# A change to a kernel

A Trainium2 kernel in raw Bass. Each change is traced through the code before it is run; then its result is given, and at the end why.

## The inputs

From the reference program:

~~~python
D_MODEL = 1024
BATCH = 1
SEQ = 256
DEPTH = 2
GRID_W = 64
CTX_LEN = 256
HEAD_DIM = 64
A_HEADS = 6
A_KV_HEADS = 2
A_GROUP = A_HEADS // A_KV_HEADS
WINDOW = 128
B_HEADS = 4
B_NOPE = 64
B_ROPE = 32
B_V = 64
B_Q_LORA = 256
B_KV_LORA = 128
C_HEADS = 6
C_KV_HEADS = 2
C_GROUP = C_HEADS // C_KV_HEADS
Q_BLOCK = 128
N_EXPERTS = 16
EXPERT_FF = 1024
CAPACITY_FACTOR = 2
N_BRANCHES = 3
ROPE_THETA = 10000.0
LN_EPS = 1e-5
RMS_EPS = 1e-6
ALPHA = (2 * DEPTH) ** 0.25
BETA = (8 * DEPTH) ** -0.25
A_SCALE = HEAD_DIM ** -0.5
B_SCALE = (B_NOPE + B_ROPE) ** -0.5
C_SCALE = HEAD_DIM ** -0.5
A_Q_W = A_HEADS * HEAD_DIM
A_KV_W = A_KV_HEADS * HEAD_DIM
C_Q_W = C_HEADS * HEAD_DIM
C_KV_W = C_KV_HEADS * HEAD_DIM
B_O_W = B_HEADS * B_V
IN_SIZES = (A_Q_W, A_KV_W, A_KV_W, B_Q_LORA, B_KV_LORA, B_ROPE, C_Q_W, C_KV_W, C_KV_W, N_BRANCHES * D_MODEL)
IN_W = sum(IN_SIZES)
BRANCH_W = A_Q_W + B_O_W + C_Q_W
kernel_name = "hybrid_diffusion_prefix_trunk"
def setup_inputs(seed: int = 0) -> dict:
    key = jax.random.key(seed)
    ks = jax.random.split(key, 24)
    nrm = lambda k, shape, scale: jax.random.normal(k, shape, jnp.float32) * scale
    gain = lambda k, shape: 1.0 + 0.02 * jax.random.normal(k, shape, jnp.float32)
    L = DEPTH
    return {
        "x": nrm(ks[0], (BATCH, SEQ, D_MODEL), 1.0),
        "c": nrm(ks[1], (BATCH, D_MODEL), 1.0),
        "ctx": nrm(ks[2], (BATCH, CTX_LEN, D_MODEL), 1.0),
        "c_ctx": nrm(ks[3], (D_MODEL,), 1.0),
        "w_ada": nrm(ks[4], (L, D_MODEL, 6 * D_MODEL), 0.5 * D_MODEL ** -0.5),
        "b_ada": nrm(ks[5], (L, 6 * D_MODEL), 0.01),
        "w_in": nrm(ks[6], (L, D_MODEL, IN_W), D_MODEL ** -0.5),
        "a_sink": nrm(ks[7], (L, A_HEADS), 0.5),
        "b_q_norm": gain(ks[8], (L, B_Q_LORA)),
        "b_kv_norm": gain(ks[9], (L, B_KV_LORA)),
        "b_w_uq": nrm(ks[10], (L, B_Q_LORA, B_HEADS * (B_NOPE + B_ROPE)), B_Q_LORA ** -0.5),
        "b_w_ukv": nrm(ks[11], (L, B_KV_LORA, B_HEADS * (B_NOPE + B_V)), B_KV_LORA ** -0.5),
        "c_q_norm": gain(ks[12], (L, HEAD_DIM)),
        "c_k_norm": gain(ks[13], (L, HEAD_DIM)),
        "w_branch": nrm(ks[14], (L, BRANCH_W, D_MODEL), A_Q_W ** -0.5),
        "w_out": nrm(ks[15], (L, D_MODEL, D_MODEL), BETA * D_MODEL ** -0.5),
        "ln1_g": gain(ks[16], (L, D_MODEL)),
        "ln1_b": nrm(ks[17], (L, D_MODEL), 0.01),
        "w_router": nrm(ks[18], (L, D_MODEL, N_EXPERTS), D_MODEL ** -0.5),
        "w_gate": nrm(ks[19], (L, N_EXPERTS, D_MODEL, EXPERT_FF), D_MODEL ** -0.5),
        "w_up": nrm(ks[20], (L, N_EXPERTS, D_MODEL, EXPERT_FF), D_MODEL ** -0.5),
        "w_down": nrm(ks[21], (L, N_EXPERTS, EXPERT_FF, D_MODEL), BETA * EXPERT_FF ** -0.5),
        "ln2_g": gain(ks[22], (L, D_MODEL)),
        "ln2_b": nrm(ks[23], (L, D_MODEL), 0.01),
    }
def setup_inputs(seed=0):
    import zlib
    import numpy as np
    out = dict(_drawn_inputs(seed))
    spreads = {}
    factors = {'ctx': 6.727,
     'c_ctx': 2.87,
     'b_ada': 8.0,
     'a_sink': 64.0,
     'b_q_norm': 8.0,
     'b_kv_norm': 8.0,
     'b_w_uq': 8.0,
     'b_w_ukv': 3.611,
     'c_q_norm': 8.0,
     'c_k_norm': 8.0,
     'ln1_b': 3.912,
     'ln2_b': 4.062}
    for name, (base, spread) in spreads.items():
        noise = np.random.default_rng([zlib.crc32(name.encode()), seed]).standard_normal(out[name].shape)
        drawn = base * np.exp(spread * noise) if base else spread * noise
        out[name] = __import__('jax').numpy.asarray(drawn.astype(out[name].dtype))
    for name, factor in factors.items():
        out[name] = (out[name] * factor).astype(out[name].dtype)
    return out
~~~

## The kernel

This version passes the check below. Parts that the changes do not touch are left out, as marked.

~~~python
import concourse.bass as bass
from concourse import mybir
from contextlib import ExitStack
F32 = mybir.dt.float32
F32R = mybir.dt.float32r
BF16 = mybir.dt.bfloat16
ALU = mybir.AluOpType
ACT = mybir.ActivationFunctionType
AX = mybir.AxisListType.X
P = 128
D = 1024
KT = D // P
DEPTH = 2
HD = 64
HEADS_A, HEADS_B = 6, 4
QK_B, ROPE_B = 96, 32
EXPERTS, CAP = 16, 32
ALPHA = (2 * DEPTH) ** 0.25
SCALE_AC, SCALE_B = HD ** -0.5, QK_B ** -0.5
LN_EPS, RMS_EPS = 1e-5, 1e-6
RING, SLOT = 9, 2048
ADA_BANK, TURN_BANK = 7, 6
GATE_COL = 1696
CHUNKS = {0: [(0, 512)], 1: [(512, 512)], 2: [(1056, 512)], 3: [(1024, 32), (1568, 128)]}
BRANCH_TILES = [(0, 3), (3, 5), (5, 8)]
SH1, SC1, G1, SH2, SC2, G2 = range(6)
C_ID, C_MASK, C_ROPE, C_IOTA, C_ALL = 0, 128, 384, 768, 800
QKV_STEPS = [("P", 1, 0), ("P", 1, 1), ("N", 0), ("P", 1, 2), ("N", 1), ("P", 1, 3), ("N", 2), ("P", 3, 0), ("N", 3),
             ("P", 3, 1), ("U", 0), ("P", 3, 2), ("U", 1), ("TB", 0), ("P", 3, 3), ("U", 2), ("TB", 1), ("P", 0, 0),
             ("U", 3), ("TB", 2), ("P", 0, 1), ("TB", 3), ("TA", 0), ("P", 0, 2), ("TA", 1), ("P", 0, 3), ("TA", 2),
             ("P", 2, 0), ("TA", 3), ("P", 2, 1), ("TC", 0), ("P", 2, 2), ("TC", 1), ("P", 2, 3), ("TC", 2)]
LAST_TURN, LAST_TURN_AT = [("TC", 3)], 2
# ... lines 33 to 37 left out
EARLY_SPLITS_AT = (24, 28)
# ... lines 39 to 45 left out
EXTRAS = [("A", 8192), ("A", 10240), ("B", 0), ("B", 2048), ("A", 2048), ("A", 4096), ("A", 6144), ("X", 0)]
# ... lines 47 to 52 left out
PAIRS = [("A", 0), ("A", 1), ("A", 2), ("B", 0), ("B", 2), ("C", 0), ("C", 1), ("C", 2)]
def head_at(j, h):
    br, first = PAIRS[j]
    return first + (h if br == "B" else 3 * h)
def trunk(nc, x, c, ctx_in, c_ctx, w_ada, b_ada, w_in, a_sink, b_q_norm, b_kv_norm, b_w_uq, b_w_ukv, c_q_norm,
          c_k_norm, w_branch, w_out, ln1_g, ln1_b, w_router, w_gate, w_up, w_down, ln2_g, ln2_b, consts, out):
    es = ExitStack()
    with es:
        def sb(name, shape):
            return es.enter_context(nc.sbuf_tensor(name, shape, F32))
        def sem(name):
            return es.enter_context(nc.semaphore(name))
        arena = nc.sbuf_base + (-nc.sbuf_base) % 64
        sizes = {"ring": RING * SLOT, "X": 4 * D, "hT": KT * 512, "A": 13312, "B": 4096, "PR": 4096, "W": 4096}
        sb("arena", [P, sum(sizes.values()) + 16])
        place, at = {}, arena
# ... lines 69 to 74 left out
        X = fixed("X", [P, 4, D])
        hT = fixed("hT", [P, KT, 512])
        A = fixed("A", [P, 13312])
        B = fixed("B", [P, 4096])
        PR = fixed("PR", [P, 4096])
        W = fixed("W", [P, 4096])
        ring_r = fixed("ring_r", [P, RING, SLOT], F32R, "ring")
        h_hi = fixed("h_hi", [P, KT, 512], F32R, "A", 4096)
        h_lo = fixed("h_lo", [P, KT, 512], F32R, "hT")
        o_hi = fixed("o_hi", [P, KT, 512], F32R, "A", 8192)
        o_lo = fixed("o_lo", [P, KT, 512], F32R, "B")
        narrow_hi = fixed("narrow_hi", [P, KT, 256], F32R, "A")
# ... lines 87 to 89 left out
        bias_cols = sb("bias_cols", [P, 48 * DEPTH])
# ... lines 91 to 98 left out
        small = sb("small", [P, 96])
# ... lines 100 to 103 left out
        ident16 = es.enter_context(nc.sbuf_tensor("ident16", [P, P], BF16))
        mask16 = es.enter_context(nc.sbuf_tensor("mask16", [P, 2, P], BF16))
        psum = es.enter_context(nc.psum_tensor("psum", [P, 8, 512], F32))
# ... lines 107 to 119 left out
        qT = {"A": part(A, 0, 3, 512), "C": part(A, 3072, 3, 512), "B": part(A, 6144, 4, 512)}
        kT = {"A": part(A, 8192, 512), "C": part(A, 8704, 512), "B": part(A, 9216, 4, 512)}
# ... lines 122 to 130 left out
        def chosen_rows(l, lo, hi, k, i):
            m = CAP * len(streams(l))
            groups = A[:, KT * m * lo:KT * m * hi].rearrange("p (g k e m) -> p g k e m", k=KT, e=4, m=m)
# ... lines 134 to 155 left out
        prob = part(PR, 0, 4, 512)
        pT = part(W, 0, 4, 1024)
# ... lines 158 to 194 left out
        masks_ready = sem("masks_ready")
        max_ready = sem("max_ready")
        prob_ready = sem("prob_ready")
# ... lines 198 to 216 left out
        groups = {}
        fills, drains = [0] * 8, [0] * 8
        turn = [0]
# ... lines 220 to 225 left out
        splits = [[] for _ in range(DEPTH)]
        def filled(eng, key):
            b, n, _ = groups[key]
            eng.wait_ge(bank_filled[b], n)
            return b
        def drained(eng, key):
            b, _, n = groups[key]
            eng.wait_ge(bank_drained[b], n)
        def second(eng, key):
            b, _, n = groups[key]
# ... lines 236 to 239 left out
        def pair_cols(k):
            return slice(256 * (k // 2) + k % 2, 256 * (k // 2) + 256, 2)
        def streams(l):
            return [0, 1] if l < DEPTH - 1 else [1]
        def tiles(l):
            return [t for s in streams(l) for t in (2 * s, 2 * s + 1)]
        def first_tile(l):
            return sum(len(tiles(i)) for i in range(l))
        def gather_cut(l, part):
            lo, hi = GATHERS[part]
            w = CAP * (hi - lo)
            return CAP * lo, w, 512 // (w * len(streams(l))) if part else 2
# ... lines 252 to 258 left out
        def split_order(l):
            f = first_splits(l)
            out = []
            for s in range(6):
                before = list(range(EARLY_SPLITS, f)) if s == 0 else []
                after = []
                if s < 5:
                    before += [f + 3 * s, f + 3 * s + 1]
                    after = [f + 3 * s + 2]
                else:
                    before += out_splits(l, 0)
# ... lines 270 to 278 stand in the diff
        for n in range(8 * len(ADA_LATER)):
            at = n if n < QKV_TURNS else QKV_TURNS + (n - QKV_TURNS) * 9 // 4
            which = ADA_LATER[n // 8]
            ada_due.setdefault(at, {})["products"] = which + (n % 8,)
            if n % 8 == 7:
                ada_due.setdefault(at, {})["move"] = which
                ada_due.setdefault(at + 2, {})["turn"] = which
                if which[1] == 2:
                    ada_due.setdefault(at + 4, {})["rows"] = which[0]
        def row_tiles(l):
            M = CAP * len(streams(l))
            return [(n, n * M + i * CAP, s) for n in range(P // M) for i, s in enumerate(streams(l))]
        @block.tensor
        def _(pe):
            def begin(key, takers=1, bank=None):
                b = turn[0] % 6 if bank is None else bank
                if bank is None:
                    turn[0] += 1
                if drains[b]:
                    pe.wait_ge(bank_drained[b], drains[b])
                fills[b] += 1
                drains[b] += takers
                groups[key] = (b, fills[b], drains[b])
                return b
            def end(ins, b):
                ins.then_inc(bank_filled[b], 1)
                return (bank_filled[b], fills[b])
# ... lines 306 to 321 left out
            def load(src, *shape, slot=None, after=None):
# ... lines 323 to 328 left out
                else:
                    home, at = EXTRAS[s - RING]
                    pieces[n] = part({"A": A, "B": B}[home], at, *shape)
# ... lines 332 to 335 left out
            def filled_event(key):
                b, n, _ = groups[key]
# ... lines 338 to 347 left out
            def may_hold(l, slot, what, e):
                name, last = UNTIL[l].get(slot, ("into", EXPERTS + 1))
                step = 2 * e if what != "down" else 2 * e + 3
# ... lines 351 to 396 left out
            def mm(o, a, b, start=True, stop=True):
                return nc.tensor.matmul(o, a, b, start=start, stop=stop, skip_group_check=True)
# ... lines 399 to 425 left out
            def first_turn(q):
                drained(pe, ("ada", 0, "first", q))
# ... lines 428 to 432 left out
            def first_half(t, w):
                b = begin(("P", 0, 1, t), takers=2, bank=t)
                drained(pe, ("hT", 0, t, 0))
# ... lines 436 to 438 left out
            def ada_turn(l, third):
                drained(pe, ("ada", l, third))
# ... lines 441 to 460 left out
            def transposes(key, sources, rows=P, takers=1, bank=None):
                b = begin(key, takers, bank)
                for i, s in enumerate(sources):
                    ins = nc.tensor.transpose(psum[0:rows, b, i * P:(i + 1) * P], s, ident)
                end(ins, b)
            def x_transposes(name, l, t, halves=(0, 1), bank=None):
                for j in halves:
                    transposes((name, l, t, j), [X[:, t, k * P:(k + 1) * P] for k in range(4 * j, 4 * j + 4)], bank=bank)
            def qkv(l, steps):
                held, turns = None, 0
                for step in steps:
                    kind, t = step[0], step[-1]
                    cut = l == DEPTH - 1 and t < 2
# ... lines 474 to 476 left out
                    if kind == "P":
                        ch = step[1]
                        width = sum(w for _, w in CHUNKS[ch])
# ... lines 480 to 482 left out
                        if second_half:
                            b = groups["P", l, ch, t][0]
                        else:
                            b = begin(("P", l, ch, t), takers=2 if ch != 0 else 1)
                        lo = 384 if cut and ch in (0, 2) else 0
                        if ch == 1:
                            drained(pe, ("hT", l, t, 0))
                            drained(pe, ("hT", l, t, 1))
                        k_first = KT // 2 if second_half else 0
                        for k in range(k_first, KT):
# ... lines 493 to 498 left out
                            ins = mm(o, hT[:, k, t * P:(t + 1) * P], w, k == 0, k == KT - 1)
                        event = end(ins, b)
                        if t == 3:
                            for n, _ in held:
# ... lines 503 to 509 left out
                    if kind == "U":
                        drained(pe, ("N", l, t))
                        if t == 0:
                            pe.wait_ge(proj_par_in, 64 * (l + 1))
                        if not cut:
                            b = begin(("UQ", l, t))
                            for j in (0, 1):
                                ins = mm(psum[:, b, 0:384], cqT[:, j, t * P:(t + 1) * P], uq[:, j, :], j == 0, j == 1)
                            end(ins, b)
                        b = begin(("UKV", l, t), takers=2)
                        end(mm(psum[:, b, :], cqT[:, 2, t * P:(t + 1) * P], ukv), b)
                    if kind == "TB":
                        pe.wait_ge(qkb_ready, 4 * l + t + 1)
                        kb = kbn[:, t % 2, :].rearrange("p (h d) -> p h d", h=4)
                        qb = qbn[:, t % 2, :].rearrange("p (h d) -> p h d", h=4)
                        if not cut:
                            transposes(("TBq", l, t), [qb[:, h, :] for h in range(4)], rows=QK_B)
                        transposes(("TBk", l, t), [kb[:, h, :] for h in range(4)], rows=QK_B)
                    if kind in ("TA", "TC"):
# ... lines 529 to 573 stand in the diff
                        br, h0 = PAIRS[j]
                        for k in range(nk):
                            for h in (0, 1):
                                col = HD * (h0 + h if br == "B" else h)
                                p = pT[:, (2 * j + h) % 4, :].rearrange("p (k q) -> p k q", q=256)
                                ins = mm(psum[HD * h:HD * h + HD, b, 0:256], V[br][:, k, col:col + HD], p[:, k, :],
                                         k == 0, k == nk - 1)
                        end(ins, b)
                return step
            def mm3(o, a_hi, a_lo, b_hi, b_lo, first, last):
                mm(o, a_hi, b_hi, first, False)
                mm(o, a_hi, b_lo, False, False)
                return mm(o, a_lo, b_hi, False, last)
            def gates(l):
# ... lines 588 to 595 left out
                sets = [(n, br) for n in (0, 1) for br in range(3)]
                def gate_pieces(n, br):
                    at = GATE_COL + br * D + n * 512
                    return [split_piece(l, [w_in[l, 512 * h:512 * h + 512, at:at + 512]], 4, 512) for h in (0, 1)]
                def branch_rows(n, br):
                    lo, hi = (P * k for k in BRANCH_TILES[br])
                    m = w_branch[l, lo:hi, n * 512:n * 512 + 512]
                    if br == 1:
                        return [m]
                    return tuple((slice(HD * g, HD * g + HD), m[192 * g:192 * g + 192, :].rearrange("(k p) n -> p k n", p=HD))
                                 for g in (0, 1))
                for n, br in sets:
                    lo_k, hi_k = BRANCH_TILES[br]
                    if (n, br) == (0, 0):
                        wg = gate_pieces(n, br)
                        for t in ts:
                            h_split[t] = split_rows(l, hT, h_hi, h_lo, t)
                    else:
                        wg = gate_pieces(n, br)
                    wb = split_piece(l, branch_rows(n, br), hi_k - lo_k, 512)
                    if (n, br) == (0, 0):
# ... lines 617 to 619 left out
                    for h in (0, 1):
                        number, m, w_hi, w_lo = wg[h]
                        for t in ts:
                            cols = slice(t * P, (t + 1) * P)
                            if h == 0:
                                banks[t] = (begin(("G", l, n, br, t)), )
# ... lines 626 to 631 left out
                            if h == 1:
                                event = end(ins, b)
# ... lines 634 to 650 left out
            def project_and_route(l):
                ts = tiles(l)
                last = len(ts) - 1
                R = EXPERTS * len(streams(l))
# ... lines 655 to 658 left out
                scores = begin(("R", l), bank=TURN_BANK)
                def turn(i):
# ... lines 661 to 664 left out
                def product(i, n):
                    t = ts[i]
                    if n == 0:
                        drained(pe, ("M", l, t, 0))
                        drained(pe, ("M", l, t, 1))
# ... lines 670 to 673 left out
                    for k in range(KT):
                        _, _, w_hi, w_lo = wo[n][k // 4]
# ... lines 676 to 686 left out
                def score(i):
# ... lines 688 to 691 left out
                    for k in range(KT):
                        if k % 4 == 0:
                            drained(pe, ("h2T", l, t, k // 4))
# ... lines 695 to 727 left out
            def choose(l):
                R = EXPERTS * len(streams(l))
# ... lines 730 to 738 left out
            def experts(l):
# ... lines 740 to 742 left out
                def into(e):
# ... lines 744 to 747 left out
                    for part, (lo, _) in enumerate(GATHERS):
                        if e == lo and part:
                            for k0 in range(0, KT, gather_cut(l, part)[2]):
                                drained(pe, ("XS", l, part, k0))
                    for kp in range(4):
                        if e == 0:
                            if kp < 3:
                                gather_rows(l, 0, 2 * kp + 2)
                            drained(pe, ("XS", l, 0, 2 * kp))
# ... lines 757 to 770 left out
                def down(e):
                    drained(pe, ("HT", l, e))
# ... lines 773 to 812 left out
                def scattered_in(half):
                    for h in range(4 * half, 4 * half + 4):
                        drained(pe, ("OT", l, h))
# ... lines 816 to 852 left out
            b = begin("c", bank=ADA_BANK)
            end(nc.tensor.transpose(psum[:, b, 0:2 * KT], cin[:, :], ident[0:2 * KT, 0:2 * KT]), b)
            pe.wait_ge(bias_in, 32)
            b = begin("bias", bank=TURN_BANK)
            end(nc.tensor.transpose(psum[:, b, 0:48 * DEPTH], bias_rows[:, :], ident[0:48 * DEPTH, 0:48 * DEPTH]), b)
# ... lines 858 to 861 left out
            for t in (0, 1):
                x_transposes("hT", 0, t, (0, ), bank=FIRST_BANKS[t])
# ... lines 864 to 868 left out
            for t in (2, 3):
                x_transposes("hT", 0, t, (0, ), bank=FIRST_BANKS[t - 2])
# ... lines 871 to 875 left out
            for t in (0, 1):
                x_transposes("hT", 0, t, (1, ), bank=FIRST_BANKS[t])
            first_turn(1)
            free(n, first_half(3, first_in))
            for t in (2, 3):
                x_transposes("hT", 0, t, (1, ), bank=FIRST_BANKS[t - 2])
# ... lines 882 to 889 stand in the diff
                experts(l)
                close_slots()
        @block.sync
        def _(sp):
            sp.dma_start(ident, consts[:, C_ID:C_ID + P]).then_inc(consts_in, 16)
            for dst, src, n, after in stream:
# ... lines 896 to 903 left out
                if isinstance(src, tuple):
                    for where, rows in src:
                        sp.dma_start(dst[where], rows).then_inc(landed, 16)
# ... lines 907 to 921 left out
            for i, t in enumerate(tiles(DEPTH - 1)):
                sp.wait_ge(x_ready, 2 * first_tile(DEPTH) - len(tiles(DEPTH - 1)) + i + 1)
                sp.dma_start(out[0, i * P:(i + 1) * P, :], X[:, t, :]).then_inc(out_stored, 16)
            sp.wait_ge(out_stored, 16 * len(tiles(DEPTH - 1)))
        @block.gpsimd
        def _(pool):
# ... lines 928 to 933 left out
            def store_rows(l):
                drained(pool, ("adaR", l))
# ... lines 936 to 938 left out
            def norm_par(l, second):
# ... lines 940 to 947 left out
                w = D * CAP * len(streams(l)) // P
                at = 0
                for n in range(D // w):
                    for s in streams(l):
# ... lines 952 to 979 left out
        def _(act):
# ... lines 981 to 986 left out
            def run(ins):
                steps[0] += 1
                ins.then_inc(act_step, 1)
# ... lines 990 to 1003 left out
            def ada_hook(step):
# ... lines 1005 to 1007 left out
                if "rows" in due:
                    b = filled(act, ("adaR", due["rows"]))
                    if due["rows"]:
                        act.wait_ge(mod_stored, 16 * due["rows"])
# ... lines 1012 to 1025 left out
            def qkv(l, steps):
                turns = 0
                for step in steps:
# ... lines 1029 to 1042 left out
                    if kind == "P" and step[1] == 1:
# ... lines 1044 to 1046 left out
                        if cut:
                            run(nc.scalar.activation(sq[:, 0:128], psum[:, b, 384:512], ACT.Square,
                                                     accum_out=small[:, 1:2]))
                            nc.scalar.copy(V["A"][:, t, :], psum[:, b, 0:P]).then_inc(bank_drained[b], 1)
                            settle()
                            nc.scalar.activation(small[:, 3:4], small[:, 1:2], ACT.Sqrt, bias=eps[:, 1:2],
                                                 scale=1.0 / 128).then_inc(root_ready, 1)
                            continue
                        nc.scalar.copy(V["A"][:, t, :], psum[:, b, 0:P])
                        run(nc.scalar.activation(sq[:, 0:256], psum[:, b, 128:384], ACT.Square,
                                                 accum_out=small[:, 0:1]))
                        settle()
                        nc.scalar.activation(sq[:, 0:128], psum[:, b, 384:512], ACT.Square,
                                             accum_out=small[:, 1:2]).then_inc(bank_drained[b], 1)
                        run(nc.scalar.activation(small[:, 2:3], small[:, 0:1], ACT.Sqrt, bias=eps[:, 1:2],
                                                 scale=1.0 / 256))
                        settle()
                        nc.scalar.activation(small[:, 3:4], small[:, 1:2], ACT.Sqrt, bias=eps[:, 1:2],
                                             scale=1.0 / 128).then_inc(root_ready, 1)
                    if kind == "P" and step[1] == 3:
                        b = filled(act, ("P", l, 3, t))
                        nc.scalar.copy(V["C"][:, t, :], psum[:, b, 32:160]).then_inc(bank_drained[b], 1)
                    if kind == "P" and step[1] == 2:
# ... lines 1070 to 1075 left out
                        nc.scalar.activation(small[:, 12 + lo // 64:20], small[:, 4 + lo // 64:12], ACT.Sqrt,
                                             bias=eps[:, 1:2], scale=1.0 / HD).then_inc(root_ready, 1)
                    if kind == "N":
                        b = filled(act, ("N", l, t))
                        first = 2 if cut else 0
                        nc.scalar.copy(cqT[:, first:3, cols],
                                       psum[:, b, 0:P * (3 - first)].rearrange("p (j q) -> p j q", q=P)) \
                            .then_inc(bank_drained[b], 1)
                    if kind == "U":
                        b = filled(act, ("UKV", l, t))
                        nc.scalar.copy(V["B"][:, t, :].rearrange("p (h d) -> p h d", h=4),
                                       psum[:, b, :].rearrange("p (h d) -> p h d", h=4)[:, :, HD:]) \
                            .then_inc(bank_drained[b], 1)
                    if kind == "TB":
                        if not cut:
                            b = filled(act, ("TBq", l, t))
                            nc.scalar.mul(qT["B"][0:QK_B, :, cols],
                                          psum[0:QK_B, b, :].rearrange("p (h q) -> p h q", h=4), SCALE_B) \
                                .then_inc(bank_drained[b], 1)
                        b = filled(act, ("TBk", l, t))
                        nc.scalar.copy(kT["B"][0:QK_B, :, cols], psum[0:QK_B, b, :].rearrange("p (h q) -> p h q", h=4)) \
                            .then_inc(bank_drained[b], 1)
                    if kind in ("TA", "TC"):
                        if not cut:
                            b = filled(act, (kind + "r", l, t))
                            nc.scalar.mul(qT[kind[1]][:, :, cols],
                                          psum[:, b, 0:384].rearrange("p (h q) -> p h q", h=3), SCALE_AC)
                            nc.scalar.copy(kT[kind[1]][:, cols], psum[:, b, 384:512]).then_inc(bank_drained[b], 1)
# ... lines 1104 to 1149 stand in the diff
                if where:
                    n, m = where
                    act.wait_ge(slot_filled[slot_of[n]], counts[n])
                    if prior[m] is not None:
                        act.wait_ge(*freed[prior[m]])
                nc.scalar.copy(hi, src).then_inc(split_high, 1)
            def norm_root(n):
                act.wait_ge(var_ready, n)
                nc.scalar.activation(small[:, 43:44], small[:, 42:43], ACT.Sqrt, bias=eps[:, 0:1]) \
                    .then_inc(std_ready, 1)
            step = QKV_TURNS
            first_move(0)
            act.wait_ge(mod_cols, 1)
            for t in range(4):
                modulated("hT", 0, t, SC1, SH1)
            first_move(1)
            act.dma_start(cst[:, C_MASK:C_ALL], consts[:, C_MASK:C_ALL]).then_inc(tables_in, 16)
            for l in range(DEPTH):
                n_gates = 6 * first_tile(l)
# ... lines 1169 to 1176 stand in the diff
                        high(l, i)
                    for t in tiles(l):
                        b = filled(act, ("G", l, n, br, t))
                        i = n_gates
                        n_gates += 1
                        if i >= 4:
# ... lines 1183 to 1185 left out
                    for i in after:
                        high(l, i)
                ts = tiles(l)
                for i, t in enumerate(ts):
# ... lines 1190 to 1193 left out
                    if i in (1, len(ts) - 1):
                        for o in out_splits(l, 1) if len(ts) == 2 else out_splits(l, 1)[i // 3:i // 3 + 1]:
                            high(l, o)
# ... lines 1197 to 1203 left out
                scores = affn[:, :, 0:EXPERTS * len(streams(l))]
                nc.scalar.activation(scores, scores, ACT.Exp).then_inc(aff_exp, 1)
                M = CAP * len(streams(l))
                def gathered(part):
                    lo, w, per = gather_cut(l, part)
                    for k0 in range(0, KT, per):
                        b = filled(act, ("XS", l, part, k0))
                        at = 0
                        for k in range(k0, k0 + per):
                            for i, s in enumerate(streams(l)):
# ... lines 1214 to 1246 left out
        def _(dve):
            steps = [0]
            V_ = nc.vector
            def run(ins):
                steps[0] += 1
                ins.then_inc(dve_step, 1)
                dve.wait_ge(dve_step, steps[0])
# ... lines 1254 to 1322 left out
            def qkv(l, steps):
                turns = 0
                for step in steps:
# ... lines 1326 to 1334 left out
                    if kind == "P" and step[1] == 1:
# ... lines 1336 to 1341 left out
                        first = 1 if cut else 0
# ... lines 1343 to 1353 left out
                    if kind == "P" and step[1] == 3:
                        b = second(dve, ("P", l, 3, t))
                        if l == 0 and t == 2:
                            dve.wait_ge(tables_in, 16)
                            V_.tensor_copy(ident16[:, :], ident)
                            V_.tensor_copy(mask16[:, :, :], cst[:, C_MASK:C_ROPE].rearrange("p (q k) -> p q k", q=2)) \
                                .then_inc(masks_ready, 1)
# ... lines 1361 to 1365 left out
                    if kind == "U":
# ... lines 1367 to 1370 left out
                        if not cut:
# ... lines 1372 to 1375 left out
                            else:
                                V_.tensor_copy(qb[:, :, 0:HD], src[:, :, 0:HD])
                                run(V_.tensor_copy(xg[:, 0:128].rearrange("p (h d) -> p h d", h=4), src[:, :, HD:]))
                                rope(t, xg[:, 0:128], [(qb[:, :, HD:], lambda v: v[:, 0:128].rearrange(
# ... lines 1380 to 1382 left out
                        V_.tensor_copy(kb[:, :, 0:HD],
                                       psum[:, b, :].rearrange("p (h d) -> p h d", h=4)[:, :, 0:HD]) \
                            .then_inc(bank_drained[b], 1)
                        drained(dve, ("P", l, 3, t))
                        V_.tensor_copy(kb[:, :, HD:], krr[:, t, :].unsqueeze(1).to_broadcast([P, 4, ROPE_B])) \
                            .then_inc(qkb_ready, 1)
                    if kind == "P" and step[1] == 0:
# ... lines 1390 to 1399 left out
                    if kind == "P" and step[1] == 2:
# ... lines 1401 to 1403 left out
                        V_.tensor_reduce(small[:, 4 + h0:12],
                                         sq[:, 64 * h0:512].rearrange("p (h d) -> p h d", d=HD), AX, ALU.add) \
                            .then_inc(sumsq_ready, 1)
                        dve.wait_ge(root_ready, 8 * l + 4 + t + 1)
                        run(V_.reciprocal(small[:, 32 + h0:40], small[:, 12 + h0:20]))
                        nh = 8 - h0
                        run(V_.tensor_tensor(xg[:, 64 * h0:512].rearrange("p (h d) -> p h d", d=HD),
                                             psum[:, b, 64 * h0:512].rearrange("p (h d) -> p h d", d=HD),
                                             small[:, 32 + h0:40].unsqueeze(2).to_broadcast([P, nh, HD]), ALU.mult))
# ... lines 1413 to 1417 left out
                        g6 = gain_q.unsqueeze(1).to_broadcast([P, 6, HD])
                        g2 = gain_k.unsqueeze(1).to_broadcast([P, 2, HD])
                        k2 = xg[:, 384:512].rearrange("p (h d) -> p h d", d=HD)
                        if t < 2:
                            if not cut:
                                V_.tensor_tensor(paired(i), by_group(xg),
                                                 gain_q.unsqueeze(1).unsqueeze(1).to_broadcast([P, 2, 3, HD]), ALU.mult)
                            V_.tensor_tensor(knat[:, i, :].rearrange("p (h d) -> p h d", d=HD), k2, g2, ALU.mult) \
                                .then_inc(qk_ready, 1)
                        else:
                            q6 = xg[:, 0:384].rearrange("p (h d) -> p h d", d=HD)
                            V_.tensor_tensor(q6, q6, g6, ALU.mult)
# ... lines 1430 to 1464 stand in the diff
                if n:
                    dve.wait_ge(std_ready, n)
                V_.bn_aggr(small[:, 41:43], stats[:, t, :, :].rearrange("p a b -> p (a b)")).then_inc(var_ready, 1)
                dve.wait_ge(std_ready, n + 1)
                run(V_.reciprocal(small[:, 46:47], small[:, 43:44]))
                run(V_.scalar_tensor_tensor(xt, xt, small[:, 41:42], norm_g, ALU.subtract, ALU.mult))
                run(V_.scalar_tensor_tensor(X[:, t, :], xt, small[:, 46:47], norm_b, ALU.mult, ALU.add))
                mark(x_ready)
            def low(l, i):
                src, _, lo, hi_read, _ = splits[l][i]
# ... lines 1475 to 1483 left out
            def residual(l, t, n):
# ... lines 1485 to 1488 left out
                drained(dve, ("Y", l, t, n))
                run(V_.scalar_tensor_tensor(xh, xh, ALPHA, half, ALU.mult, ALU.add))
                run(V_.bn_stats(stats[:, t, n, :], xh))
            def affinity(l):
                n = len(streams(l))
                b = filled(dve, ("R", l))
                scores = psum[:, b, 0:2 * EXPERTS * n].rearrange("p (i s e) -> p i s e", i=2, s=n)
                a = affn[:, :, 0:EXPERTS * n].rearrange("p i (s e) -> p i s e", s=n)
                peak = small[:, 48:48 + 2 * n].rearrange("p (i s) -> p i s", i=2)
                total = small[:, 52:52 + 2 * n].rearrange("p (i s) -> p i s", i=2)
                run(V_.tensor_reduce(peak, scores, AX, ALU.max))
                V_.tensor_tensor(a, scores, peak.unsqueeze(3).to_broadcast([P, 2, n, EXPERTS]), ALU.subtract) \
# ... lines 1501 to 1503 left out
                run(V_.tensor_reduce(total, a, AX, ALU.add))
                run(V_.reciprocal(total, total))
                run(V_.tensor_tensor(a, a, total.unsqueeze(3).to_broadcast([P, 2, n, EXPERTS]), ALU.mult))
            def route(l):
                S0 = streams(l)[0]
                R = EXPERTS * len(streams(l))
# ... lines 1510 to 1556 left out
            def experts(l):
                M = CAP * len(streams(l))
# ... lines 1559 to 1566 left out
                def normalized(i, t):
                    for n in (0, 1):
                        run(V_.bn_stats(stats[:, t, n, :], X[:, t, 512 * n:512 * n + 512]))
                    layer_norm(l, t, 2 * first_tile(l) + len(tiles(l)) + i, X[:, t, :])
                def scatter(g):
                    if G == 4:
                        for n in range(G):
                            add_rows(("SC", l, g, n), slice(2, 4), slice(Wd * n, Wd * n + Wd))
                        if g == 4:
                            for n in range(G):
                                drained(dve, ("SC", l, g, n))
# ... lines 1578 to 1580 left out
                    for i, t in enumerate((0, 1, 2, 3) if g == 4 else (0, 2, 1, 3)):
                        for n in range(G):
                            add_rows(("SC", l, g, t, n), slice(t, t + 1), slice(Wd * n, Wd * n + Wd))
                        if g == 4:
                            for n in range(G):
                                drained(dve, ("SC", l, g, t, n))
                            normalized(i, t)
                for e in range(EXPERTS + 1):
                    if e < EXPERTS:
                        b = filled(dve, ("HU", l, e))
                        drained(dve, ("HG", l, e))
# ... lines 1592 to 1596 left out
                    if e == RAISE_AT:
                        last = len(GATHERS) - 1
                        filled(dve, ("XS", l, last, KT - gather_cut(l, last)[2]))
                        for t in tiles(l):
                            run(V_.tensor_scalar(X[:, t, :], X[:, t, :], ALPHA, None, ALU.mult))
# ... lines 1602 to 1611 left out
            V_.tensor_copy(bias_cols[:, :], psum[:, b, 0:48 * DEPTH]).then_inc(bank_drained[b], 1)
            drained(dve, "bias")
            first_columns(0)
            first_columns(1)
            for t in range(4):
                modulated("hT", 0, t, SC1, SH1)
            step = QKV_TURNS
            for l in range(DEPTH):
                qkv(l, DVE_FIRST + QKV_NEXT if l else QKV_STEPS)
                dve.wait_ge(sink_in, 16 * (l + 1))
# ... lines 1622 to 1629 stand in the diff
                for (before, after), (n, br) in zip(split_order(l), [(n, br) for n in (0, 1) for br in range(3)]):
                    for i in before:
                        low(l, i)
                    for t in tiles(l):
                        b = filled(dve, ("BR", l, n, br, t))
                        drained(dve, ("G", l, n, br, t))
# ... lines 1636 to 1638 left out
                        V_.tensor_tensor(dst if br == 0 else gtmp, sg[:, i % 4, :], psum[:, b, :], ALU.mult) \
                            .then_inc(gate_used, 1)
                        mark(bank_drained[b])
                        if br:
                            dve.wait_ge(gate_used, i + 1)
                            run(V_.tensor_tensor(dst, dst, gtmp, ALU.add))
                            if br == 2 and n == 1:
# ... lines 1646 to 1663 left out
        at = C_ROPE + 192 * q
# ... lines 1665 to 1691 left out
~~~

## The check

Each version is built for the chip and then run in the instruction-level simulator with its race detector on. The run must end, and the outputs must be finite and agree with the reference within bounds. A version can fail by a data race, a semaphore race, a deadlock, NaN or inf, wrong values, a read of memory that it has not written, or a refusal by the build. The simulator fills memory that was never written with NaN and refuses most reads of bytes that still belong to an earlier tile. The race detector takes semaphore waits and drains, with what follows from them, as order. Queue order serves between TensorE's matmuls and transposes, except in the row-tile case below; on another engine it does not order a compute instruction's write after an earlier compute instruction's read, whatever the distance. It also counts as data races, when nothing orders them, two engines on one PSUM bank and 32-partition quadrant, reads included; two matmuls from different row tiles of one tiling mode into one bank and quadrant; and two Pool instructions in which different Q7 cores both read or both write the same 16 partitions, the cores being counted from each operand's start partition. A wait on an engine's compute instruction covers its earlier compute instructions. Most reads of SBUF or PSUM bytes last written under another tensor's name are refused, padding included.

## Change 1, to the kernel above

~~~diff
--- before.py
+++ after.py
@@ -270,9 +270,15 @@
                 out.append((before, after))
             return out
         def units(l, s):
-            return [(4 * j + 2 * q + h, j, h, q) for j in range(8) for q in (0, 1) for h in (0, 1)]
-        def unit_base(l, s):
-            return 32 * (2 * l + s) if l == 0 else 64
+            return [(s, 4 * j + 2 * q + h, j, h, q) for j in range(8) for q in (0, 1) for h in (0, 1)]
+        def all_units(l):
+            return [unit for s in streams(l) for unit in units(l, s)]
+        def unit_before(l, i, back):
+            s, u = all_units(l)[i - back][0:2]
+            return "T", l, s, u
+        def pair_before(l, i, back):
+            s, _, j = all_units(l)[i - 4 * back][0:3]
+            return "O", l, s, j
         ADA_LATER = [(0, 1), (0, 2), (1, 0), (1, 1), (1, 2)]
         QKV_TURNS = 16
         ada_due = {}
@@ -529,45 +535,49 @@
                         pe.wait_ge(qk_ready, 8 * l + t + 1 + 4 * (kind == "TC"))
                         q = [] if cut else [qn[:, t % 2, P * r:P * r + P] for r in range(3)]
                         transposes((kind + "r", l, t), q + [knat[:, t % 2, :]])
-            def attention(l, s, step):
-                nk = 2 if s == 0 else 4
-                us = units(l, s)
+            def scores(l, pair):
+                for s, u, j, h, q in pair:
+                    br, first = PAIRS[j]
+                    t, nk = 2 * s + q, 4 if s else 2
+                    b = begin(("S", l, s, u))
+                    if br == "B":
+                        mm_in = qT["B"][0:QK_B, first + h, t * P:(t + 1) * P], kT["B"][0:QK_B, first + h, 0:nk * P]
+                    else:
+                        rows = slice(HD * h, HD * h + HD)
+                        mm_in = qT[br][rows, first, t * P:(t + 1) * P], kT[br][rows, 0:nk * P]
+                    if u % 4 == 0 and (j == 0 or PAIRS[j - 1][0] != br):
+                        for tt in range(4):
+                            drained(pe, (f"T{br}k" if br == "B" else f"T{br}r", l, tt))
+                            if br == "B" and not (l == DEPTH - 1 and tt < 2):
+                                drained(pe, ("TBq", l, tt))
+                    masked = br == "A" and s == 1
+                    ins = mm(psum[:, b, 0:nk * P], *mm_in, True, not masked)
+                    if not masked:
+                        end(ins, b)
+                for s, u, j, h, q in pair:
+                    if PAIRS[j][0] == "A" and s == 1:
+                        pe.wait_ge(masks_ready, 1)
+                        b = groups["S", l, s, u][0]
+                        at = 256 + P * (1 - q)
+                        end(mm(psum[:, b, at:at + P], ident16[:, :], mask16[:, q, :], False, True), b)
+            def attention(l, step):
+                us = all_units(l)
+                scores(l, us[0:2])
                 for i in range(len(us) + 5):
-                    if s == streams(l)[0] and i == LAST_TURN_AT:
+                    if i == LAST_TURN_AT:
                         qkv(l, LAST_TURN)
-                    for u, j, h, q in us[i:i + 2] if i % 2 == 0 else ():
-                        br, first = PAIRS[j]
-                        t = 2 * s + q
-                        b = begin(("S", l, s, u))
-                        if br == "B":
-                            mm_in = qT["B"][0:QK_B, first + h, t * P:(t + 1) * P], kT["B"][0:QK_B, first + h, 0:nk * P]
-                        else:
-                            rows = slice(HD * h, HD * h + HD)
-                            mm_in = qT[br][rows, first, t * P:(t + 1) * P], kT[br][rows, 0:nk * P]
-                        if u % 4 == 0 and (j == 0 or PAIRS[j - 1][0] != br):
-                            for tt in range(4):
-                                drained(pe, (f"T{br}k" if br == "B" else f"T{br}r", l, tt))
-                                if br == "B" and not (l == DEPTH - 1 and tt < 2):
-                                    drained(pe, ("TBq", l, tt))
-                        masked = br == "A" and s == 1
-                        ins = mm(psum[:, b, 0:nk * P], *mm_in, True, not masked)
-                        if not masked:
-                            end(ins, b)
-                    for u, j, h, q in us[i:i + 2] if i % 2 == 0 and s == 1 else ():
-                        if PAIRS[j][0] == "A":
-                            pe.wait_ge(masks_ready, 1)
-                            b = groups["S", l, s, u][0]
-                            at = 256 + P * (1 - q)
-                            end(mm(psum[:, b, at:at + P], ident16[:, :], mask16[:, q, :], False, True), b)
+                    if i % 2 == 0:
+                        scores(l, us[i + 2:i + 4])
                     if l == 0:
                         ada_hook(step)
                     step += 1
                     if 3 <= i < len(us) + 3:
-                        u = us[i - 3][0]
-                        pe.wait_ge(prob_ready, unit_base(l, s) + u + 1)
-                        transposes(("T", l, s, u), [prob[:, u % 4, k * P:(k + 1) * P] for k in range(nk)])
-                    if i >= 5 and us[i - 5][0] % 4 == 3:
-                        u, j, _, _ = us[i - 5]
+                        s, u = us[i - 3][0:2]
+                        pe.wait_ge(prob_ready, 64 * l + i - 3 + 1)
+                        transposes(("T", l, s, u), [prob[:, u % 4, k * P:(k + 1) * P] for k in range(4 if s else 2)])
+                    if i >= 5 and us[i - 5][1] % 4 == 3:
+                        s, u, j, _, _ = us[i - 5]
+                        nk = 4 if s else 2
                         for v in range(u - 3, u + 1):
                             drained(pe, ("T", l, s, v))
                         b = begin(("O", l, s, j))
@@ -882,8 +892,7 @@
             step = QKV_TURNS
             for l in range(DEPTH):
                 qkv(l, PE_FIRST + QKV_NEXT if l else QKV_STEPS)
-                for s in streams(l):
-                    step = attention(l, s, step)
+                step = attention(l, step)
                 gates(l)
                 project_and_route(l)
                 choose(l)
@@ -1104,46 +1113,46 @@
                         else:
                             b = filled(act, (kind + "r", l, t))
                             nc.scalar.copy(kT[kind[1]][:, cols], psum[:, b, 0:P]).then_inc(bank_drained[b], 1)
-            def attention(l, s, step):
-                nk = 2 if s == 0 else 4
-                us = units(l, s)
+            def attention(l, step):
+                us = all_units(l)
                 for i in range(len(us) + 5):
-                    if s == streams(l)[0] and i == LAST_TURN_AT:
+                    if i == LAST_TURN_AT:
                         qkv(l, LAST_TURN)
                     if i < len(us):
-                        u, j, h, q = us[i]
+                        s, u, j, h, q = us[i]
                         br, head = PAIRS[j][0], head_at(j, h)
+                        n = 512 if s else 256
                         b = filled(act, ("S", l, s, u))
-                        act.wait_ge(max_ready, unit_base(l, s) + u + 1)
-                        if u >= 4:
-                            filled(act, ("T", l, s, u - 4))
+                        act.wait_ge(max_ready, 64 * l + i + 1)
+                        if i >= 4:
+                            filled(act, unit_before(l, i, 4))
                         c4 = 64 + 4 * (u % 4)
                         if br == "A":
                             nc.scalar.activation(small[:, c4 + 1:c4 + 2], sink[:, head:head + 1], ACT.Exp,
                                                  bias=small[:, c4:c4 + 1])
-                        nc.scalar.activation(prob[:, u % 4, 0:nk * P], psum[:, b, 0:nk * P], ACT.Exp,
+                        nc.scalar.activation(prob[:, u % 4, 0:n], psum[:, b, 0:n], ACT.Exp,
                                              bias=small[:, c4:c4 + 1],
                                              accum_out=small[:, c4 + 2:c4 + 3]).then_inc(bank_drained[b], 1)
                     if l == 0:
                         ada_hook(step)
                     step += 1
                     if 3 <= i < len(us) + 3:
-                        u, j, h, q = us[i - 3]
+                        s, u, j, h, q = us[i - 3]
+                        nk = 4 if s else 2
                         b = filled(act, ("T", l, s, u))
-                        hd = 2 * j + h
-                        if hd >= 4:
-                            filled(act, ("O", l, s, (hd - 4) // 2))
-                        p = pT[:, hd % 4, :].rearrange("p (k q) -> p k q", q=256)
+                        if i - 3 >= 8:
+                            filled(act, pair_before(l, i - 3, 2))
+                        p = pT[:, (2 * j + h) % 4, :].rearrange("p (k q) -> p k q", q=256)
                         nc.scalar.copy(p[:, 0:nk, q * P:(q + 1) * P],
                                        psum[:, b, 0:nk * P].rearrange("p (k q) -> p k q", k=nk)) \
                             .then_inc(bank_drained[b], 1)
-                    if i >= 5 and us[i - 5][0] % 4 == 3:
-                        j = us[i - 5][1]
+                    if i >= 5 and us[i - 5][1] % 4 == 3:
+                        s, _, j, _, _ = us[i - 5]
                         b = filled(act, ("O", l, s, j))
                         nc.scalar.copy(oT[:, j, 256 * s:256 * s + 256], psum[:, b, 0:256]) \
                             .then_inc(bank_drained[b], 1)
-                    if s == 1 and i in EARLY_SPLITS_AT:
-                        high(l, EARLY_SPLITS_AT.index(i))
+                    if i < len(us) and us[i][0] == 1 and us[i][1] in EARLY_SPLITS_AT:
+                        high(l, EARLY_SPLITS_AT.index(us[i][1]))
                 return step
             def high(l, i):
                 src, hi, _, _, where = splits[l][i]
@@ -1169,8 +1178,7 @@
                 qkv(l, ACT_FIRST + QKV_NEXT if l else QKV_STEPS)
                 if l == 0:
                     ada_hook(QKV_TURNS - 1)
-                for s in streams(l):
-                    step = attention(l, s, step)
+                step = attention(l, step)
                 drained(act, ("O", l, 1, 7))
                 for (before, after), (n, br) in zip(split_order(l), [(n, br) for n in (0, 1) for br in range(3)]):
                     for i in before:
@@ -1430,35 +1438,35 @@
                             run(V_.tensor_tensor(k2, k2, g2, ALU.mult))
                             rope(t, xg, heads_out(i, cut), 8, 16)
                             mark(qk_ready)
-            def attention(l, s, step):
-                nk = 2 if s == 0 else 4
-                us = units(l, s)
+            def attention(l, step):
+                us = all_units(l)
                 for i in range(len(us) + 5):
                     if i < len(us):
-                        u, j, h, q = us[i]
+                        s, u, j, h, q = us[i]
                         br, head = PAIRS[j][0], head_at(j, h)
+                        n = 512 if s else 256
                         b = filled(dve, ("S", l, s, u))
                         c4 = 64 + 4 * (u % 4)
                         if br == "A":
-                            run(V_.tensor_reduce(small[:, c4 + 3:c4 + 4], psum[:, b, 0:nk * P], AX, ALU.max,
-                                                 negate=True))
+                            run(V_.tensor_reduce(small[:, c4 + 3:c4 + 4], psum[:, b, 0:n], AX, ALU.max, negate=True))
                             V_.tensor_scalar(small[:, c4:c4 + 1], small[:, c4 + 3:c4 + 4], nsink[:, head:head + 1],
                                              None, ALU.min).then_inc(max_ready, 1)
                         else:
-                            V_.tensor_reduce(small[:, c4:c4 + 1], psum[:, b, 0:nk * P], AX, ALU.max, negate=True) \
+                            V_.tensor_reduce(small[:, c4:c4 + 1], psum[:, b, 0:n], AX, ALU.max, negate=True) \
                                 .then_inc(max_ready, 1)
                     if l == 0:
                         ada_hook(step)
                     step += 1
                     if 1 <= i < len(us) + 1:
-                        u, j, h, q = us[i - 1]
+                        s, u, j, h, q = us[i - 1]
+                        n = 512 if s else 256
                         c4 = 64 + 4 * (u % 4)
                         drained(dve, ("S", l, s, u))
                         if PAIRS[j][0] == "A":
                             run(V_.tensor_tensor(small[:, c4 + 2:c4 + 3], small[:, c4 + 2:c4 + 3],
                                                  small[:, c4 + 1:c4 + 2], ALU.add))
                         run(V_.reciprocal(small[:, c4 + 2:c4 + 3], small[:, c4 + 2:c4 + 3]))
-                        V_.tensor_scalar(prob[:, u % 4, 0:nk * P], prob[:, u % 4, 0:nk * P],
+                        V_.tensor_scalar(prob[:, u % 4, 0:n], prob[:, u % 4, 0:n],
                                          small[:, c4 + 2:c4 + 3], None, ALU.mult).then_inc(prob_ready, 1)
                 return step
             def layer_norm(l, t, n, xt):
@@ -1622,8 +1630,7 @@
                 run(V_.tensor_scalar(nsink[:, :], sink[:, :], -1.0, None, ALU.mult))
                 if l == 0:
                     ada_hook(QKV_TURNS - 1)
-                for s in streams(l):
-                    step = attention(l, s, step)
+                step = attention(l, step)
                 n_gates = 6 * first_tile(l)
                 for i in range(EARLY_SPLITS):
                     low(l, i)
~~~

### Trace

1. Inventory of the hunks, in order.
 - `units` now yields five-tuples with `s`. `all_units(l)` joins the streams: 64 units in layer 0, 32 in layer 1. `unit_before` and `pair_before` name the groups four units and `back` pairs back. `unit_base` goes.
 - TensorE: `scores(l, pair)` holds the S matmuls. `attention` issues `us[0:2]` before the loop and `us[i+2:i+4]` at even i. T and O groups stay at lags 3 and 5. The `prob_ready` count becomes `64 * l + i - 3 + 1`.
 - TensorE caller: one `attention(l, step)` call per layer.
 - ScalarE: merged loop with `max_ready` 64*l+i+1, and waits on T four units back and on O two pairs back. It touches `prob`, `pT`, `small` and `oT`. `high` is keyed on u in (24, 28).
 - ScalarE caller, then VectorE loop and caller: same merge, width `n` of 512 or 256.

2. Counts. Layer 0 increments `max_ready` and `prob_ready` 64 times each, and layer 1 adds 32. The old base was 32*s in layer 0 and 64 in layer 1. The new 64*l+i+1 gives 1..64 and 65..96, so the values agree. Position i and u are congruent mod 4 because each stream has 32 units, so slot `u % 4` keeps rotating at the stream boundary.

3. Buffer reuse on `prob`. At position i ScalarE writes slot `u % 4` after `filled(act, unit_before(l, i, 4))`. For i=32 this names ("T", 0, 0, 28), the last reader of slot 0. It covers the boundary that previously had no `u >= 4` wait inside a stream.

4. Buffer reuse on `pT`. Slot (2*j+h)%4 is used by pair j and again by pair j+2. For position 8, `pair_before(l, 8, 2)` takes `all_units[0]`, giving O of pair 0. For position 32 it takes position 24, j=6 of stream 0, whose slots are 0 and 1, matching new j=0. The reader is named correctly.

5. Operands of the early scores. `scores` still waits for the TA, TB or TC drains at the first unit of each branch. `LAST_TURN` is issued at i=2. C units start at u=20, issued at i=18, so ("TCr", l, 3) is already in `groups`. The mask matmul still waits on `masks_ready` and closes its own bank. No missing producer appears here.

6. Bank rotation, the main effect of moving S earlier. `begin` uses `b = turn[0] % 6` and then `pe.wait_ge(bank_drained[b], drains[b])`, where `drains[b]` includes the latest group put in that bank. Thus every rotating group waits for the drain of the group six allocations before it. Can TensorE now wait for a drain that sits behind its own result on ScalarE?

7. Layer 1 is the cleanest case: `ada_hook` runs only for l == 0. Numbering allocations from the first S as 0:
 - before the loop: S0=0, S1=1
 - i=0: S2=2, S3=3
 - i=2: `qkv(l, LAST_TURN)` takes TC3r=4, then S4=5, S5=6
 - i=3: T0=7
 - i=4: S6=8, S7=9, T1=10
 - i=5: T2=11
 - i=6: S8=12, S9=13, T3=14
 - i=7: T4=15
 - i=8: S10=16, S11=17, T5=18, O0=19

8. The early waits. S5 needs S0's drain, T0 needs S1's, S6 and S7 need S2's and S3's; ScalarE does these exps at i=0..3. The exp of unit 3 precedes the T0 copy in its iteration. T2 (11) needs S4 (5), drained by ScalarE at i=4 after T0, before its T1 copy. T3 (14) needs S6 (8): ScalarE i=6 starts its exp after T2's copy, and T2 is already issued. T4 (15) needs S7 (9), whose exp at i=7 needs T3 filled, already issued. T5 (18) needs S8 (12), whose exp at i=8 needs T4 filled, also issued. All of these advance.

9. O0 at i=8: `us[3][1] % 4 == 3`, so `b = begin(("O", l, s, j))` takes allocation 19. Six before it is 13, S9. TensorE therefore waits until S9 has been drained. S9 has one taker, the ScalarE exp with `.then_inc(bank_drained[b], 1)`, which is at ScalarE iteration i=9.

10. ScalarE order at i=8: exp of S8, copy of T5 after `filled(act, ("T", l, s, u))`, then `i >= 5 and us[i - 5][1] % 4 == 3` holds, so `b = filled(act, ("O", l, s, j))` waits for O0. Only after that does i=9 begin with the exp of S9. So TensorE waits for S9's drain before O0's matmuls, and ScalarE waits for O0 before S9's exp. Each engine executes its own stream in order; no other engine increments this drain for S9. The cycle is closed.

11. Does this follow from the move, rather than from a miscount that the old code shares? Old issue at i=8: S8, S9, T5, O0, preceded by T4 at i=7 and S6, S7, T3 at i=6. Six before O0 is S7, whose exp is at ScalarE i=7, before the O0 wait. The old code is live. The new code puts S10 and S11 between, shifting the dependence to S9.

12. Does the hang depend on hidden lines? The starting bank does not matter, since only the distance of six counts, and `LAST_TURN` comes before S9. In layer 0 the body of `ada_hook` on TensorE is left out. Its groups probably use banks 7 and 6, as `ADA_BANK` and `TURN_BANK` suggest. If so, the same cycle occurs at i=8 of layer 0. Layer 1 has no hook and reaches the cycle regardless.

13. Remaining places. The `high` calls at u 24 and 28 of stream 1 keep their order, after O copies of earlier pairs. VectorE's `n` matches the `nk * P` columns TensorE wrote. Operand kinds and sizes are unchanged, so no build rule comes up.

14. Weighing: widths, semaphore counts and slot reuse hold across the joined streams. The bank wait of the first O group cannot be met on any schedule, because ScalarE reaches S9's exp only after consuming O0. The forecast is a deadlock between TensorE and ScalarE at iteration 8 of attention, before any output could be compared.

Verdict before the run: it deadlocks (chance of passing: 3 in 100).

### Result

The version deadlocked.

~~~text
DeadlockException: Deadlock detected!
simulate(): machine quiescent with 50 timeline(s) still parked — deadlock:
  core 0 I-10855: parked on SemWait { wait: SyncWait { sync_type: semaphore, id: 112, ant_name: Some("bank_drained4"), wait_mode: sem_ge_imm, wait_value: Some(14), wait_reg: None }, receive_overhead_ns: 7 }
  core 0 I-668: parked on SemWait { wait: SyncWait { sync_type: semaphore, id: 112, ant_name: Some("bank_drained4"), wait_mode: sem_ge_imm, wait_value: Some(14), wait_reg: None }, receive_overhead_ns: 29 }
[cut]
~~~

## Trying a fix

Steps 9 and 10 found it. Both printed timelines wait for bank_drained4 to reach 14, likely S9's drain awaited by O0's begin; the message names neither engine nor group. The repair must allocate the early S pair after the iteration's T and O groups.

~~~diff
--- before.py
+++ after.py
@@ -567,6 +567,4 @@
                     if i == LAST_TURN_AT:
                         qkv(l, LAST_TURN)
-                    if i % 2 == 0:
-                        scores(l, us[i + 2:i + 4])
                     if l == 0:
                         ada_hook(step)
@@ -590,4 +588,6 @@
                                          k == 0, k == nk - 1)
                         end(ins, b)
+                    if i % 2 == 0:
+                        scores(l, us[i + 2:i + 4])
                 return step
             def mm3(o, a_hi, a_lo, b_hi, b_lo, first, last):
~~~

With T5=16, O0=17, S10=18 and S11=19, O0 waits for T2 (11). S11 waits for S8 and T6 for S9, whose exps ScalarE reaches once O0 is issued. The nine allocations per four iterations repeat this safely across the stream boundary. No `max_ready` or `prob_ready` count and no SBUF buffer changes. The left-out `ada_hook` body, which now precedes the early scores in an iteration, and a hidden race remain the risks. Chance of passing: 85 in 100.

The patched version passed the check.

The patched version passed the check; it was not run on a chip. The patch cures the cycle: O0 now waits for T2, and the two hunks passed together as one move. "must allocate" is too strong: a bank outside the six for O would also remove the wait on S9. "whose exps ScalarE reaches once O0 is issued" fails for S8, whose exp precedes that wait. It gives up issuing the early pair ahead of the iteration's T and O.

## Why change 1 failed

The rule comes from the code: `begin` takes `turn[0] % 6` and waits for every earlier drain of that bank, so a rotating group waits for the group six allocations back. Before the change each S pair was issued at its own iteration, which put S7 six before O0, and ScalarE reaches S7's exp before it waits for O0. A chip would hang too: the waits are in the program, and the Trainium skill names unsatisfiable semaphore waits as a cause of hangs.

The trace in hindsight. The forecast was right. Steps 9 and 10 decided it, and recounting steps 7, 8 and 11 gives the same order and the same S7 for the old code. The close of step 12 goes too far.

Step 12 rested on left-out lines for layer 0, with "probably use banks 7 and 6". The message prints no layer, but its count of 14 does: layer 0's attention alone makes 145 rotating groups (64 S, 64 T, 16 O and the TC turn), at least 24 of them in bank 4, so every wait on `bank_drained4` in layer 1 would name more than 14. The result therefore settles that the run stopped in layer 0, so the step's claim that layer 1 "reaches the cycle regardless" is false: layer 1 holds the same cycle in its code, but the failing run never gets there. The patched version passed with both layers run.

To carry over. When a change alters the order or number of groups in a rotating PSUM bank scheme, renumber the allocations and check, for each group, that the drains of the group one rotation back do not depend on the new group, directly or through an engine that blocks on it first.
